# A change to a kernel

A Trainium2 kernel in Tile for eight cores. Each change is traced through the code before it is run; then its result is given, and at the end why.

## The inputs

From the reference program:

~~~python
D_MODEL = 1024
BATCH = 1
SEQ = 1024
DEPTH = 2
N_MIXERS = 2
N_CONV_LAYERS = (DEPTH + 1) // 2
N_ATTN_LAYERS = DEPTH // 2
WIDTH = D_MODEL
N_PROJ = 4
CONV_K = 3
N_DIFF_HEADS = 8
HEAD_DIM = 64
V_DIM = 2 * HEAD_DIM
N_MAPS = 2 * N_DIFF_HEADS
NUM_BUCKETS = 32
MAX_EXACT = NUM_BUCKETS // 2
REL_MAX_DIST = 128
Q_BLOCK = 128
RMS_EPS = 1e-6
kernel_name = "hybrid_shortconv_diffattn_trunk"
_drawn_inputs = setup_float32
def setup_float32(seed: int = 0) -> dict:
    key = jax.random.key(0)
    ks = jax.random.split(key, 13)
    f32 = jnp.float32
    x = jax.random.normal(ks[0], (BATCH, SEQ, D_MODEL), f32)
    norm_g = 1.0 + 0.02 * jax.random.normal(ks[1], (DEPTH, D_MODEL), f32)
    w_in = jax.random.normal(ks[2], (DEPTH, D_MODEL, N_PROJ * WIDTH), f32) * D_MODEL ** -0.5
    w_out = jax.random.normal(ks[3], (DEPTH, WIDTH, D_MODEL), f32) * WIDTH ** -0.5
    conv_w = jax.random.normal(ks[4], (N_CONV_LAYERS, WIDTH, CONV_K), f32) * CONV_K ** -0.5
    lambda_q1 = 0.1 * jax.random.normal(ks[5], (N_ATTN_LAYERS, HEAD_DIM), f32)
    lambda_k1 = 0.1 * jax.random.normal(ks[6], (N_ATTN_LAYERS, HEAD_DIM), f32)
    lambda_q2 = 0.1 * jax.random.normal(ks[7], (N_ATTN_LAYERS, HEAD_DIM), f32)
    lambda_k2 = 0.1 * jax.random.normal(ks[8], (N_ATTN_LAYERS, HEAD_DIM), f32)
    subln_g = 1.0 + 0.02 * jax.random.normal(ks[9], (N_ATTN_LAYERS, V_DIM), f32)
    rel_bias = 0.5 * jax.random.normal(ks[10], (NUM_BUCKETS, N_MAPS), f32)
    final_g = 1.0 + 0.02 * jax.random.normal(ks[11], (D_MODEL,), f32)
    return {"x": x, "norm_g": norm_g, "w_in": w_in, "w_out": w_out, "conv_w": conv_w,
            "lambda_q1": lambda_q1, "lambda_k1": lambda_k1, "lambda_q2": lambda_q2,
            "lambda_k2": lambda_k2, "subln_g": subln_g, "rel_bias": rel_bias,
            "final_g": final_g}
def setup_float32(seed=0):
    import zlib
    import numpy as np
    out = dict(_drawn_inputs(seed))
    spreads = {}
    factors = {'lambda_q1': 64.0,
     'lambda_q2': 3.051,
     'lambda_k2': 4.731,
     'subln_g': 21.768,
     'final_g': 8.003}
    for name, (base, spread) in spreads.items():
        noise = np.random.default_rng([zlib.crc32(name.encode()), seed]).standard_normal(out[name].shape)
        drawn = base * np.exp(spread * noise) if base else spread * noise
        out[name] = __import__('jax').numpy.asarray(drawn.astype(out[name].dtype))
    for name, factor in factors.items():
        out[name] = (out[name] * factor).astype(out[name].dtype)
    return out
def setup_inputs():
    return {k: jnp.asarray(v).astype(jnp.bfloat16) for k, v in setup_float32(0).items()}
~~~

## The kernel

This version passes the check below.

~~~python
import math
import ml_dtypes
import numpy as np
import concourse.bass as bass
from concourse import mybir
A = mybir.AluOpType
AF = mybir.ActivationFunctionType
AX = mybir.AxisListType.X
BF = mybir.dt.bfloat16
F32 = mybir.dt.float32
W8 = ("core_a", "core_b", "hbm")
CHUNKS = ((0, 4), (4, 8))
NT = 8
EPS = 1e-6
LAMBDA_INIT = 0.8 - 0.6 * math.exp(-0.3)
MASK = -1e30
SYNC = mybir.DependencyInfo(mybir.DependencyClass.Sync, mybir.DependencyReason.DATA)
def input_shard_spec():
    return {
        "x": (None, None, W8),
        "conv_w": (None, W8, None),
        "rel_bias": (None, W8),
    }
def _bucket(d):
    d = np.asarray(d, np.int64)
    ds = np.maximum(d, 1).astype(np.float32)
    large = 16 + (np.log(ds / np.float32(16)) / np.float32(math.log(8)) * np.float32(16)).astype(np.int32)
    return np.where(d < 16, d, np.minimum(large, 31))
def _onehots():
    oh = np.zeros((33, 2, 384), np.float32)
    for x in range(383):
        for j, d in ((0, 255 - x), (1, x - 127)):
            if d < 0:
                oh[32, j, x] = 1.0
            else:
                oh[int(_bucket(d)), j, x] += 1.0
                oh[31, j, x] -= 1.0
    return oh.reshape(33, 768)
def kernel(tc, ins, outs):
    nc = tc.nc
    out = outs[0]
    G = [list(range(8))]
    PE, DVE, ACT, POOL, SP = nc.tensor, nc.vector, nc.scalar, nc.gpsimd, nc.sync
    C = len(CHUNKS)
    eye = np.eye(128, dtype=np.float32)
    cst = nc.inline_tensor(np.concatenate([eye, eye[::-1]], 1).astype(ml_dtypes.bfloat16), name="cst")
    ohs = nc.inline_tensor(_onehots().astype(ml_dtypes.bfloat16), name="ohs")
    scr = nc.dram_tensor("bias_scr", [2, 768], BF)
    ET = mybir.EngineType
    with tc.sbuf_pool(name="sb", bufs=1) as sb, tc.sbuf_pool(name="wk", bufs=2) as wk, \
            tc.psum_pool(name="mm", bufs=2) as pmm, tc.psum_pool(name="s", bufs=3) as ps2:
        def mm_tile(name):
            return pmm.tile([128, 512], F32, name=name, tag="mm")
        def pair_tile(name):
            return ps2.tile([128, 1024], F32, name=name, tag="s")
        xs = [sb.tile([128, 4, 128], BF, name=f"xs{c}") for c in range(2)]
        def load_xs(c):
            SP.dma_start(out=xs[c][:], in_=ins["x"][0, c * 512:(c + 1) * 512].rearrange("(t p) d -> p t d", p=128))
        cs = sb.tile([128, 2, 128], BF, name="cs")
        cw = sb.tile([128, 3], BF, name="cw")
        ng = sb.tile([128, 1], BF, name="ng")
        load_xs(0)
        ACT.dma_start(out=cs[:], in_=cst[:].rearrange("p (a b) -> p a b", a=2))
        ident, flip = cs[:, 0], cs[:, 1]
        pid = SP.partition_id()
        wi = [sb.tile([128, 4, 8, 128], BF, name=f"wi{l}") for l in range(2)]
        wo = [sb.tile([128, 8, 1024], BF, name=f"wo{l}") for l in range(2)]
        def load_wi(l, g):
            wv = ins["w_in"][l].rearrange("(k p) (g c) -> p g k c", p=128, g=4)
            return SP.dma_start(out=wi[l][:, g], in_=wv[:, g, :, bass.ds(pid * 128, 128)])
        def load_wo(l, j):
            wv = ins["w_out"][l].rearrange("(r p) d -> p r d", p=128)
            return SP.dma_start(out=wo[l][:, 2 * j:2 * j + 2], in_=wv[:, 2 * j:2 * j + 2])
        def after(ins_, dep):
            tc.add_manual_dep(ins_.ins, dep.ins.name, SYNC, reason="pace the load")
            return ins_
        SP.dma_start(out=ng[:], in_=ins["norm_g"][0, bass.ds(pid * 128, 128)].unsqueeze(1))
        load_xs(1)
        load_wi(0, 1)
        ones = sb.tile([128, 512], BF, name="ones")
        DVE.memset(ones[:], 1.0)
        onesd = sb.tile([8, 1], F32, name="onesd")
        DVE.memset(onesd[:], 1.0 / 1024.0)
        mhalf = sb.tile([128, 8], F32, name="mhalf")
        DVE.memset(mhalf[:], -0.5)
        rb = sb.tile([33, 2], BF, name="rb")
        DVE.memset(rb[32:33, :], MASK)
        v0 = sb.tile([128, 2 + NT * 128], BF, name="v0")
        DVE.memset(v0[:, 0:2], 0.0)
        def shared(name, shape, dt=BF):
            return [sb.tile(shape, dt, name=f"{name}{c}") for c in range(2)]
        xall0 = shared("xall0_", [128, 8, 512])
        pall = shared("pall", [8, 512], F32)
        yall = [shared(f"yall{l}_", [128, 8, 64]) for l in range(2)]
        xres = shared("xres", [128, 8, 64])
        xall1 = shared("xall1_", [128, 8, 512])
        fall = shared("fall", [128, 8, 512])
        allbufs = [t[:] for grp in (xall0, pall, xres, *yall, xall1, fall) for t in grp]
        x1b = shared("x1b", [128, 512])
        qT = sb.tile([128, NT * 128], BF, name="qT")
        kT = sb.tile([128, NT * 128], BF, name="kT")
        szT = sb.tile([128, NT * 128], BF, name="szT")
        va = sb.tile([128, NT, 128], BF, name="va")
        y1 = shared("y1", [128, 512])
        hk = sb.tile([128, 2, 256], BF, name="hk")
        nlam = sb.tile([128, 1], F32, name="nlam")
        with tc.collective(replica_groups=G, shared_outs=allbufs, sems=14) as cc, \
                tc.manual_schedule(engines={ET.PE, ET.DVE, ET.Activation, ET.Pool}):
            sems = iter(cc.sems)
            def allgather(dst, src, rows=False):
                s = next(sems)
                pat = "R p f -> S (R p) f" if rows else "R p f -> S p R f"
                inc = cc.remote_dma_broadcast_einops(dst, src, remote_sem=s, repeat=pat)
                cc.wait_inc(s, inc, acquire=[dst])
            def alltoall(dst, src):
                s = next(sems)
                inc = cc.remote_dma_broadcast_einops(dst, src.rearrange("p (s f) -> p s f", s=8), remote_sem=s,
                                                     rearrange="R P S F -> S P R F")
                cc.wait_inc(s, inc, acquire=[dst])
            def warm(n):
                pw = mm_tile("warm")
                for _ in range(n):
                    PE.matmul(pw[:], lhsT=ones[:, 0:128], rhs=ones[:], start=True, stop=True)
            marks = {}
            def x_stage(c):
                ps = mm_tile("xt")
                for t in range(4):
                    PE.matmul(ps[:, t * 128:(t + 1) * 128], lhsT=xs[c][:, t], rhs=ident, start=True, stop=True)
                if c == 0:
                    DVE.tensor_copy(ngf[:], ng[:])
                xg = wk.tile([128, 512], BF, name="xg")
                marks["xg", c] = DVE.tensor_scalar(out=xg[:], in0=ps[:], scalar1=ngf[:, 0:1], scalar2=None, op0=A.mult)
                sq = wk.tile([128, 512], BF, name="sq")
                ACT.activation(out=sq[:], in_=ps[:], func=AF.Square)
                allgather(xall0[c][:], xg[:])
                xT = wk.tile([128, 512], BF, name="xT")
                return ps, sq, xT
            def x_rows(c, ps_x, sq, xT):
                pr = mm_tile("ssp")
                PE.matmul(pr[0:1, :], lhsT=ones[:, 0:1], rhs=sq[:], start=True, stop=True)
                ssr = wk.tile([1, 512], F32, name="ssr")
                ACT.activation(out=ssr[:], in_=pr[0:1, :], func=AF.Copy)
                allgather(pall[c][:], ssr[:], rows=True)
                ACT.activation(out=xT[:], in_=ps_x[:], func=AF.Copy)
            def norm_scales(c):
                pc = mm_tile("pc")
                for t in range(4):
                    PE.matmul(pc[:, t:t + 1], lhsT=pall[c][:, t * 128:(t + 1) * 128], rhs=onesd[:], start=True, stop=True)
                ms = wk.tile([128, 4], F32, name="ms")
                DVE.tensor_scalar(out=ms[:], in0=pc[:, 0:4], scalar1=EPS, scalar2=None, op0=A.add)
                rc = wk.tile([128, 4], F32, name="rc")
                POOL.tensor_tensor(out=rc[:], in0=ms[:], in1=mhalf[:, 0:4], op=A.pow)
                dg = wk.tile([128, 4, 128], BF, name="dg")
                DVE.tensor_tensor(out=dg[:], in0=ident.unsqueeze(1).to_broadcast([128, 4, 128]),
                                  in1=rc[:].unsqueeze(2).to_broadcast([128, 4, 128]), op=A.mult)
                return dg
            def norm_bcast(dg):
                pr = mm_tile("pr")
                PE.matmul(pr[:], lhsT=ones[:, 0:128], rhs=dg[:].rearrange("p t f -> p (t f)"), start=True, stop=True)
                rb2 = wk.tile([128, 512], BF, name="rbc2")
                ACT.activation(out=rb2[:], in_=pr[:], func=AF.Square)
                rb1 = wk.tile([128, 512], BF, name="rbc")
                ACT.activation(out=rb1[:], in_=pr[:], func=AF.Copy)
                return rb1, rb2
            def gate0(g, c, dst, ks=range(8)):
                for k in ks:
                    m = PE.matmul(dst, lhsT=wi[0][:, g, k], rhs=xall0[c][:, k], start=(k == 0), stop=(k == 7))
                return m
            L0 = [{}, {}]
            def l0_cu(c):
                s = L0[c]
                cu = s["cu"] = pair_tile("cu")
                marks["c", c] = gate0(1, c, cu[:, 0:512])
                marks["u", c] = gate0(2, c, cu[:, 512:1024])
            def l0_z(c):
                s = L0[c]
                zb = s["zb"] = pair_tile("zb")
                dg = norm_scales(c)
                gate0(3, c, zb[:, 0:512], range(0, 4))
                r, r2 = norm_bcast(dg)
                marks["z", c] = gate0(3, c, zb[:, 0:512], range(4, 8))
                cu = s["cu"]
                c1 = wk.tile([128, 512], BF, name="c1")
                DVE.tensor_tensor(out=c1[:], in0=cu[:, 0:512], in1=r2[:], op=A.mult)
                o = 2 + c * 512
                DVE.tensor_tensor(out=v0[:, o:o + 512], in0=cu[:, 512:1024], in1=c1[:], op=A.mult)
                z1 = wk.tile([128, 512], BF, name="z1")
                DVE.tensor_tensor(out=z1[:], in0=zb[:, 0:512], in1=r[:], op=A.mult)
                th = wk.tile([128, 512], BF, name="th")
                ACT.activation(out=th[:], in_=z1[:], func=AF.Tanh, scale=0.5)
                zr = wk.tile([128, 512], BF, name="zr")
                DVE.tensor_tensor(out=zr[:], in0=z1[:], in1=r[:], op=A.mult)
                t1r = s["t1r"] = wk.tile([128, 512], BF, name="t1r")
                DVE.scalar_tensor_tensor(out=t1r[:], in0=th[:], scalar=1.0, in1=zr[:], op0=A.add, op1=A.mult)
            def l0_conv(c):
                s = L0[c]
                cv = mm_tile("cv")
                o = c * 512
                for j in range(3):
                    PE.matmul(cv[:], lhsT=cdiag[:, j], rhs=v0[:, o + j:o + j + 512], start=(j == 0), stop=(j == 2))
                m = s["m"] = wk.tile([128, 512], BF, name="m")
                DVE.tensor_tensor(out=m[:], in0=cv[:], in1=s["t1r"][:], op=A.mult)
            def l0_b(c, ks):
                marks["b", c] = gate0(0, c, L0[c]["zb"][:, 512:1024], ks)
            def l0_y(c):
                s = L0[c]
                y = wk.tile([128, 512], BF, name="y0")
                DVE.tensor_tensor(out=y[:], in0=s["zb"][:, 512:1024], in1=s["m"][:], op=A.mult)
                alltoall(yall[0][c][:], y[:])
            def out_mm(l, c):
                ps = mm_tile("o")
                if l == 0:
                    for j in range(4):
                        for h in range(2):
                            PE.matmul(ps[h * 64:(h + 1) * 64, j * 128:(j + 1) * 128], lhsT=xres[c][:, h * 4 + j], rhs=ident,
                                      start=(j == 0), stop=False)
                else:
                    PE.matmul(ps[:], lhsT=ident, rhs=x1b[c][:], start=True, stop=False)
                for k in range(8):
                    for h in range(2):
                        PE.matmul(ps[h * 64:(h + 1) * 64, :], lhsT=yall[l][c][:, k], rhs=wo[l][:, k, h * 512:(h + 1) * 512],
                                  start=False, stop=(k == 7))
                sq = wk.tile([128, 512], BF, name="osq")
                ss = wk.tile([128, 1], F32, name="oss")
                ACT.activation(out=sq[:], in_=ps[:], func=AF.Square, accum_out=ss[:])
                return ps, ss
            def own_rsqrt(ss):
                pf = mm_tile("pf")
                PE.matmul(pf[:, 0:1], lhsT=fold[:], rhs=ss[:], start=True, stop=True)
                ms = wk.tile([128, 1], F32, name="oms")
                DVE.tensor_scalar(out=ms[:], in0=pf[:, 0:1], scalar1=EPS, scalar2=None, op0=A.add)
                r = wk.tile([128, 1], F32, name="orn")
                POOL.tensor_tensor(out=r[:], in0=ms[:], in1=mhalf[:, 0:1], op=A.pow)
                return r
            def x1_copy(c, ps):
                DVE.tensor_copy(x1b[c][:], ps[:])
            def x1_diag(r):
                dg = wk.tile([128, 128], BF, name="odg")
                DVE.tensor_scalar(out=dg[:], in0=ident, scalar1=r[:, 0:1], scalar2=None, op0=A.mult)
                return dg
            def x1_send(c, dg):
                pt = mm_tile("x1t")
                for j in range(4):
                    PE.matmul(pt[:, j * 128:(j + 1) * 128], lhsT=x1b[c][:, j * 128:(j + 1) * 128], rhs=dg[:], start=True, stop=True)
                xg = wk.tile([128, 8, 64], BF, name="xg1")
                marks["xg1", c] = DVE.tensor_tensor(out=xg[:].rearrange("p (h j) f -> p j h f", h=2),
                                                    in0=pt[:].rearrange("p (j h f) -> p j h f", j=4, h=2),
                                                    in1=g1[:].rearrange("p (h j) -> p j h", h=2).unsqueeze(3).to_broadcast([128, 4, 2, 64]),
                                                    op=A.mult)
                allgather(xall1[c][:], xg[:].rearrange("p k f -> p (k f)"))
            def gate1(g, c, dst, ks=range(8)):
                xv = xall1[c][:].rearrange("p r (k f) -> p r k f", k=8)
                d = dst.rearrange("p (r f) -> p r f", r=8)
                for k in ks:
                    m = PE.matmul(d, lhsT=wi[1][:, g, k], rhs=xv[:, :, k], start=(k == 0), stop=(k == 7))
                return m
            L1 = [{}, {}]
            def q_gate(c, ks):
                if 0 in ks:
                    L1[c]["qk"] = pair_tile("qk")
                gate1(0, c, L1[c]["qk"][:, 0:512], ks)
                if 7 in ks:
                    ACT.activation(out=qT[:, c * 512:(c + 1) * 512], in_=L1[c]["qk"][:, 0:512], func=AF.Copy, scale=0.125)
            def k_gate(c):
                gate1(1, c, L1[c]["qk"][:, 512:1024])
                DVE.tensor_copy(kT[:, c * 512:(c + 1) * 512], L1[c]["qk"][:, 512:1024])
            def v_gate(c):
                pv = L1[c]["vz"] = pair_tile("vz")
                for t in range(4):
                    for k in range(8):
                        for h in range(2):
                            PE.matmul(pv[h * 64:(h + 1) * 64, t * 128:(t + 1) * 128],
                                      lhsT=xall1[c][:, 2 * t + h, k * 64:(k + 1) * 64], rhs=wi[1][:, 2, k],
                                      start=(k == 0), stop=(k == 7))
                ACT.activation(out=va[:, 4 * c:4 * c + 4], in_=pv[:, 0:512].rearrange("p (t f) -> p t f", t=4), func=AF.Copy)
            def z_gate(c):
                pz = L1[c]["vz"][:, 512:1024]
                marks["z1", c] = gate1(3, c, pz)
                th = wk.tile([128, 512], BF, name="th1")
                ACT.activation(out=th[:], in_=pz, func=AF.Tanh, scale=0.5)
                DVE.scalar_tensor_tensor(out=szT[:, c * 512:(c + 1) * 512], in0=th[:], scalar=1.0, in1=pz, op0=A.add, op1=A.mult)
            AT = [{} for _ in range(NT)]
            def S(t):
                s = AT[t]
                kw = (t + 1) * 128
                sp = [pair_tile("sp") for m in range(2)]
                for b0 in range(0, kw, 512):
                    b1 = min(b0 + 512, kw)
                    lo = max(b0, (t - 1) * 128)
                    for m in range(2):
                        p = slice(m * 64, m * 64 + 64)
                        PE.matmul(sp[m][:, b0:b1], lhsT=qT[p, t * 128:(t + 1) * 128], rhs=kT[p, b0:b1], start=True, stop=(lo >= b1))
                    if lo < b1:
                        h0 = lo - (t - 1) * 128
                        for m in range(2):
                            PE.matmul(sp[m][:, lo:b1], lhsT=flip, rhs=hk[:, m, h0:h0 + b1 - lo], start=False, stop=True)
                nm = wk.tile([128, 2], F32, name="nm", bufs=4)
                sm = wk.tile([128, 2], F32, name="sm", bufs=4)
                ps = []
                for m in range(2):
                    DVE.tensor_reduce(out=nm[:, m:m + 1], in_=sp[m][:, :kw], axis=AX, op=A.max, negate=True)
                    p = wk.tile([128, 1024], BF, name=f"p{m}", bufs=3)
                    ACT.activation(out=p[:, :kw], in_=sp[m][:, :kw], func=AF.Exp, bias=nm[:, m:m + 1], accum_out=sm[:, m:m + 1])
                    ps.append(p)
                s["p"], s["sm"] = ps, sm
            def C(t):
                s = AT[t]
                kw = (t + 1) * 128
                rr = s["rr"] = wk.tile([128, 2], F32, name="rr", bufs=4)
                DVE.reciprocal(rr[:], s["sm"][:])
                cf = wk.tile([128, 1], F32, name="cf", bufs=4)
                DVE.scalar_tensor_tensor(out=cf[:], in0=rr[:, 1:2], scalar=nlam[:, 0:1], in1=s["sm"][:, 0:1], op0=A.mult, op1=A.mult)
                p1 = s["p"][1]
                DVE.tensor_scalar(out=p1[:, :kw], in0=p1[:, :kw], scalar1=cf[:, 0:1], scalar2=None, op0=A.mult)
            def T(t):
                s = AT[t]
                p0, p1 = s["p"]
                aT = s["aT"] = wk.tile([128, 1024], BF, name="aT")
                for b in range(0, t + 1, 4):
                    n = min(4, t + 1 - b)
                    pa = mm_tile("pa")
                    for i in range(n):
                        d, sl = pa[:, i * 128:(i + 1) * 128], slice((b + i) * 128, (b + i + 1) * 128)
                        PE.matmul(d, lhsT=p0[:, sl], rhs=ident, start=True, stop=False)
                        PE.matmul(d, lhsT=p1[:, sl], rhs=ident, start=False, stop=True)
                    ACT.activation(out=aT[:, b * 128:(b + n) * 128], in_=pa[:, 0:n * 128], func=AF.Copy)
            def V(t):
                s = AT[t]
                po = mm_tile("po")
                for k in range(t + 1):
                    PE.matmul(po[:, 0:128], lhsT=s["aT"][:, k * 128:(k + 1) * 128], rhs=va[:, k], start=(k == 0), stop=(k == t))
                jk = wk.tile([128, 128], BF, name="jk")
                ss = wk.tile([128, 1], F32, name="ass", bufs=4)
                ACT.activation(out=jk[:], in_=po[:, 0:128], func=AF.Square, scale=s["rr"][:, 0:1], accum_out=ss[:])
                ms = wk.tile([128, 1], F32, name="ams", bufs=4)
                DVE.tensor_scalar(out=ms[:], in0=ss[:], scalar1=1.0 / 128.0, scalar2=EPS, op0=A.mult, op1=A.add)
                rn = wk.tile([128, 1], F32, name="arn", bufs=4)
                POOL.tensor_tensor(out=rn[:], in0=ms[:], in1=mhalf[:, 0:1], op=A.pow)
                ob = s["ob"] = wk.tile([128, 128], BF, name="ob", bufs=4)
                DVE.tensor_scalar(out=ob[:], in0=po[:, 0:128], scalar1=s["rr"][:, 0:1], scalar2=rn[:, 0:1], op0=A.mult, op1=A.mult)
            def F(t):
                pt = pmm.tile([128, 1024], BF, name="ot", tag="mm")
                PE.transpose(pt[:, 0:128], AT[t]["ob"][:], ident)
                c, i = divmod(t, 4)
                DVE.scalar_tensor_tensor(out=y1[c][:, i * 128:(i + 1) * 128], in0=pt[:, 0:128], scalar=sgf[:, 0:1],
                                         in1=szT[:, t * 128:(t + 1) * 128], op0=A.mult, op1=A.mult)
            def finish(c, ps, r):
                fo = wk.tile([128, 512], BF, name="fo")
                DVE.scalar_tensor_tensor(out=fo[:], in0=ps[:], scalar=r[:, 0:1], in1=fgp[:], op0=A.mult, op1=A.mult)
                allgather(fall[c][:], fo[:])
                for h in range(2):
                    eng = SP if h == 0 else ACT
                    eng.dma_start(out=out[0, c * 512:(c + 1) * 512, h * 512:(h + 1) * 512].rearrange("(r p) d -> p r d", r=8),
                                  in_=fall[c][h * 64:(h + 1) * 64])
            ngf = sb.tile([128, 1], F32, name="ngf")
            warm(7)
            xst = [x_stage(0)]
            x_rows(0, *xst[0])
            xst.append(x_stage(1))
            x_rows(1, *xst[1])
            for c in range(2):
                alltoall(xres[c][:], xst[c][2][:])
            after(load_wi(0, 2), marks["xg", 0])
            after(load_wi(0, 3), marks["xg", 0])
            after(load_wi(0, 0), marks["xg", 0])
            SP.dma_start(out=cw[:], in_=ins["conv_w"][0])
            id2 = sb.tile([128, 64], BF, name="id2")
            DVE.tensor_tensor(out=id2[:], in0=ident[:, 0:64], in1=ident[:, 64:128], op=A.add)
            fold = sb.tile([128, 128], F32, name="fold")
            for h in range(2):
                DVE.tensor_scalar(out=fold[:, h * 64:(h + 1) * 64], in0=id2[:], scalar1=1.0 / 1024.0, scalar2=None, op0=A.mult)
            cdiag = sb.tile([128, 3, 128], BF, name="cdiag")
            cwf = sb.tile([128, 3], F32, name="cwf")
            DVE.tensor_scalar(out=cwf[:], in0=cw[:], scalar1=0.5, scalar2=None, op0=A.mult)
            for j in range(3):
                DVE.tensor_scalar(out=cdiag[:, j], in0=ident, scalar1=cwf[:, j:j + 1], scalar2=None, op0=A.mult)
            warm(14)
            l0_cu(0)
            l0_z(0)
            for j in range(4):
                after(load_wo(0, j), marks["c", 0])
            l0_conv(0)
            l0_b(0, range(8))
            l0_y(0)
            oh = sb.tile([33, 768], BF, name="oh")
            lam4 = sb.tile([128, 4, 64], BF, name="lam4")
            sg = sb.tile([128, 1], BF, name="sg")
            fgp = sb.tile([128, 512], BF, name="fgp")
            g8 = sb.tile([8, 128], BF, name="g8")
            after(SP.dma_start(out=g8[:], in_=ins["norm_g"][1].rearrange("(k p) -> k p", k=8)), marks["z", 0])
            SP.dma_start(out=oh[:], in_=ohs[:])
            SP.dma_start(out=rb[0:32, :], in_=ins["rel_bias"][:, :])
            SP.dma_start(out=sg[:], in_=ins["subln_g"].rearrange("o d -> d o"))
            for i, n in enumerate(("lambda_q1", "lambda_k1", "lambda_q2", "lambda_k2")):
                SP.dma_start(out=lam4[:, i], in_=ins[n][:, :].to_broadcast([128, 64]))
            for h in range(2):
                SP.dma_start(out=fgp[h * 64:(h + 1) * 64], in_=ins["final_g"][h * 512:(h + 1) * 512].unsqueeze(0).to_broadcast([64, 512]))
            l0_cu(1)
            l0_z(1)
            for g in (0, 1):
                after(load_wi(1, g), marks["u", 1])
            o0 = out_mm(0, 0)
            x1_copy(0, o0[0])
            l0_conv(1)
            l0_b(1, range(0, 4))
            r = own_rsqrt(o0[1])
            l0_b(1, range(4, 8))
            l0_y(1)
            dg = x1_diag(r)
            pg = mm_tile("pg")
            PE.matmul(pg[:, 0:8], lhsT=g8[:], rhs=ident[0:8, 0:8], start=True, stop=True)
            g1 = sb.tile([128, 8], F32, name="g1")
            DVE.tensor_copy(g1[:], pg[:, 0:8])
            x1_send(0, dg)
            for g in (2, 3):
                after(load_wi(1, g), marks["xg1", 0])
            pb = mm_tile("pb")
            gs = wk.tile([2, 384], BF, name="gs")
            PE.matmul(pb[0:2, 0:384], lhsT=rb[:], rhs=oh[:, 0:384], start=True, stop=True)
            DVE.tensor_copy(gs[:], pb[0:2, 0:384])
            SP.dma_start(out=scr[:, 0:384], in_=gs[:])
            for m in range(2):
                SP.dma_start(out=hk[:, m], in_=bass.AP(tensor=scr, offset=m * 768, ap=[[1, 128], [1, 256]]))
            pr = wk.tile([128, 2, 64], F32, name="lpr")
            DVE.tensor_tensor(out=pr[:], in0=lam4[:, 0:4:2], in1=lam4[:, 1:4:2], op=A.mult)
            ls = wk.tile([128, 2], F32, name="ls")
            DVE.reduce_sum(out=ls[:], in_=pr[:], axis=AX)
            le = wk.tile([128, 2], F32, name="le")
            ACT.activation(out=le[:], in_=ls[:], func=AF.Exp)
            DVE.scalar_tensor_tensor(out=nlam[:], in0=le[:, 1:2], scalar=-LAMBDA_INIT, in1=le[:, 0:1], op0=A.add, op1=A.subtract)
            sgf = sb.tile([128, 1], F32, name="sgf")
            DVE.tensor_scalar(out=sgf[:], in0=sg[:], scalar1=0.5 * (1.0 - LAMBDA_INIT), scalar2=None, op0=A.mult)
            o0 = out_mm(0, 1)
            x1_copy(1, o0[0])
            q_gate(0, range(0, 4))
            r = own_rsqrt(o0[1])
            dg = x1_diag(r)
            q_gate(0, range(4, 8))
            k_gate(0)
            x1_send(1, dg)
            for j in range(4):
                after(load_wo(1, j), marks["xg1", 1])
            S(0)
            v_gate(0)
            S(1)
            C(0)
            z_gate(0)
            T(0)
            S(2)
            C(1)
            V(0)
            T(1)
            S(3)
            C(2)
            F(0)
            V(1)
            T(2)
            q_gate(1, range(8))
            C(3)
            F(1)
            V(2)
            T(3)
            k_gate(1)
            S(7)
            F(2)
            V(3)
            v_gate(1)
            S(6)
            F(3)
            alltoall(yall[1][0][:], y1[0][:])
            C(7)
            z_gate(1)
            T(7)
            S(5)
            C(6)
            V(7)
            T(6)
            F(7)
            o1 = out_mm(1, 0)
            r = own_rsqrt(o1[1])
            S(4)
            C(5)
            V(6)
            finish(0, o1[0], r)
            T(5)
            C(4)
            F(6)
            V(5)
            T(4)
            F(5)
            V(4)
            F(4)
            alltoall(yall[1][1][:], y1[1][:])
            o1 = out_mm(1, 1)
            r = own_rsqrt(o1[1])
            finish(1, o1[0], r)
~~~

## The check

Each version is built for the chip and then run in the instruction-level simulator with its race detector on. The run must end, and the outputs must be finite and agree with the reference within bounds. A version can fail by a data race, a semaphore race, a deadlock, NaN or inf, wrong values, a read of memory that it has not written, or a refusal by the build. The simulator fills memory that was never written with NaN and refuses most reads of bytes that still belong to an earlier tile. Tile gives a tile its slot at its first write; tiles of one tag take their slots in the order in which the code first writes them, while other ready work may be reordered; a deadlock over slots is found when the kernel is built.

## Change 1, to the kernel above

~~~diff
--- before.py
+++ after.py
@@ -76,7 +76,7 @@
             return ins_
         SP.dma_start(out=ng[:], in_=ins["norm_g"][0, bass.ds(pid * 128, 128)].unsqueeze(1))
         load_xs(1)
-        load_wi(0, 1)
+        load_wi(0, 3)
         ones = sb.tile([128, 512], BF, name="ones")
         DVE.memset(ones[:], 1.0)
         onesd = sb.tile([8, 1], F32, name="onesd")
@@ -117,13 +117,13 @@
                 inc = cc.remote_dma_broadcast_einops(dst, src.rearrange("p (s f) -> p s f", s=8), remote_sem=s,
                                                      rearrange="R P S F -> S P R F")
                 cc.wait_inc(s, inc, acquire=[dst])
-            def warm(n):
-                pw = mm_tile("warm")
+            def warm(dst, n):
                 for _ in range(n):
-                    PE.matmul(pw[:], lhsT=ones[:, 0:128], rhs=ones[:], start=True, stop=True)
+                    PE.matmul(dst, lhsT=ones[:, 0:128], rhs=ones[:, 0:dst.free_size()], start=True, stop=True)
             marks = {}
-            def x_stage(c):
+            def x_stage(c, fill):
                 ps = mm_tile("xt")
+                warm(ps[:], fill)
                 for t in range(4):
                     PE.matmul(ps[:, t * 128:(t + 1) * 128], lhsT=xs[c][:, t], rhs=ident, start=True, stop=True)
                 if c == 0:
@@ -132,16 +132,18 @@
                 marks["xg", c] = DVE.tensor_scalar(out=xg[:], in0=ps[:], scalar1=ngf[:, 0:1], scalar2=None, op0=A.mult)
                 sq = wk.tile([128, 512], BF, name="sq")
                 ACT.activation(out=sq[:], in_=ps[:], func=AF.Square)
-                allgather(xall0[c][:], xg[:])
-                xT = wk.tile([128, 512], BF, name="xT")
-                return ps, sq, xT
-            def x_rows(c, ps_x, sq, xT):
+                return ps, sq, xg
+            def x_rows(c, sq, fill):
                 pr = mm_tile("ssp")
+                warm(pr[:], fill)
                 PE.matmul(pr[0:1, :], lhsT=ones[:, 0:1], rhs=sq[:], start=True, stop=True)
                 ssr = wk.tile([1, 512], F32, name="ssr")
-                ACT.activation(out=ssr[:], in_=pr[0:1, :], func=AF.Copy)
-                allgather(pall[c][:], ssr[:], rows=True)
-                ACT.activation(out=xT[:], in_=ps_x[:], func=AF.Copy)
+                marks["row", c] = ACT.activation(out=ssr[:], in_=pr[0:1, :], func=AF.Copy)
+                return ssr
+            def x_keep(c, ps):
+                xT = wk.tile([128, 512], BF, name="xT")
+                ACT.activation(out=xT[:], in_=ps[:], func=AF.Copy)
+                return xT
             def norm_scales(c):
                 pc = mm_tile("pc")
                 for t in range(4):
@@ -157,37 +159,38 @@
             def norm_bcast(dg):
                 pr = mm_tile("pr")
                 PE.matmul(pr[:], lhsT=ones[:, 0:128], rhs=dg[:].rearrange("p t f -> p (t f)"), start=True, stop=True)
+                rb1 = wk.tile([128, 512], BF, name="rbc")
+                ACT.activation(out=rb1[:], in_=pr[:], func=AF.Copy)
                 rb2 = wk.tile([128, 512], BF, name="rbc2")
                 ACT.activation(out=rb2[:], in_=pr[:], func=AF.Square)
-                rb1 = wk.tile([128, 512], BF, name="rbc")
-                ACT.activation(out=rb1[:], in_=pr[:], func=AF.Copy)
                 return rb1, rb2
             def gate0(g, c, dst, ks=range(8)):
                 for k in ks:
                     m = PE.matmul(dst, lhsT=wi[0][:, g, k], rhs=xall0[c][:, k], start=(k == 0), stop=(k == 7))
                 return m
             L0 = [{}, {}]
+            def l0_z(c, fill=0):
+                s = L0[c]
+                s["zc"] = pair_tile("zc")
+                warm(s["zc"][:, 0:512], fill)
+                marks["z", c] = gate0(3, c, s["zc"][:, 0:512])
+                s["dg"] = norm_scales(c)
             def l0_cu(c):
                 s = L0[c]
-                cu = s["cu"] = pair_tile("cu")
-                marks["c", c] = gate0(1, c, cu[:, 0:512])
-                marks["u", c] = gate0(2, c, cu[:, 512:1024])
-            def l0_z(c):
-                s = L0[c]
-                zb = s["zb"] = pair_tile("zb")
-                dg = norm_scales(c)
-                gate0(3, c, zb[:, 0:512], range(0, 4))
-                r, r2 = norm_bcast(dg)
-                marks["z", c] = gate0(3, c, zb[:, 0:512], range(4, 8))
-                cu = s["cu"]
-                c1 = wk.tile([128, 512], BF, name="c1")
-                DVE.tensor_tensor(out=c1[:], in0=cu[:, 0:512], in1=r2[:], op=A.mult)
-                o = 2 + c * 512
-                DVE.tensor_tensor(out=v0[:, o:o + 512], in0=cu[:, 512:1024], in1=c1[:], op=A.mult)
+                zc = s["zc"]
+                ub = s["ub"] = pair_tile("ub")
+                marks["c", c] = gate0(1, c, zc[:, 512:1024])
+                gate0(2, c, ub[:, 0:512], range(0, 4))
+                r, r2 = norm_bcast(s["dg"])
                 z1 = wk.tile([128, 512], BF, name="z1")
-                DVE.tensor_tensor(out=z1[:], in0=zb[:, 0:512], in1=r[:], op=A.mult)
+                DVE.tensor_tensor(out=z1[:], in0=zc[:, 0:512], in1=r[:], op=A.mult)
                 th = wk.tile([128, 512], BF, name="th")
                 ACT.activation(out=th[:], in_=z1[:], func=AF.Tanh, scale=0.5)
+                c1 = wk.tile([128, 512], BF, name="c1")
+                DVE.tensor_tensor(out=c1[:], in0=zc[:, 512:1024], in1=r2[:], op=A.mult)
+                marks["u", c] = gate0(2, c, ub[:, 0:512], range(4, 8))
+                o = 2 + c * 512
+                DVE.tensor_tensor(out=v0[:, o:o + 512], in0=ub[:, 0:512], in1=c1[:], op=A.mult)
                 zr = wk.tile([128, 512], BF, name="zr")
                 DVE.tensor_tensor(out=zr[:], in0=z1[:], in1=r[:], op=A.mult)
                 t1r = s["t1r"] = wk.tile([128, 512], BF, name="t1r")
@@ -201,14 +204,15 @@
                 m = s["m"] = wk.tile([128, 512], BF, name="m")
                 DVE.tensor_tensor(out=m[:], in0=cv[:], in1=s["t1r"][:], op=A.mult)
             def l0_b(c, ks):
-                marks["b", c] = gate0(0, c, L0[c]["zb"][:, 512:1024], ks)
+                marks["b", c] = gate0(0, c, L0[c]["ub"][:, 512:1024], ks)
             def l0_y(c):
                 s = L0[c]
                 y = wk.tile([128, 512], BF, name="y0")
-                DVE.tensor_tensor(out=y[:], in0=s["zb"][:, 512:1024], in1=s["m"][:], op=A.mult)
+                DVE.tensor_tensor(out=y[:], in0=s["ub"][:, 512:1024], in1=s["m"][:], op=A.mult)
                 alltoall(yall[0][c][:], y[:])
-            def out_mm(l, c):
-                ps = mm_tile("o")
+            def out_mm(l, c, fill=0):
+                ps = mm_tile("o") if l == 0 else pair_tile("o")[:, 0:512]
+                warm(ps[:, 0:512], fill)
                 if l == 0:
                     for j in range(4):
                         for h in range(2):
@@ -257,15 +261,16 @@
             L1 = [{}, {}]
             def q_gate(c, ks):
                 if 0 in ks:
-                    L1[c]["qk"] = pair_tile("qk")
-                gate1(0, c, L1[c]["qk"][:, 0:512], ks)
+                    L1[c]["q"] = mm_tile("q")
+                gate1(0, c, L1[c]["q"][:], ks)
                 if 7 in ks:
-                    ACT.activation(out=qT[:, c * 512:(c + 1) * 512], in_=L1[c]["qk"][:, 0:512], func=AF.Copy, scale=0.125)
+                    ACT.activation(out=qT[:, c * 512:(c + 1) * 512], in_=L1[c]["q"][:], func=AF.Copy, scale=0.125)
             def k_gate(c):
-                gate1(1, c, L1[c]["qk"][:, 512:1024])
-                DVE.tensor_copy(kT[:, c * 512:(c + 1) * 512], L1[c]["qk"][:, 512:1024])
+                pk = mm_tile("k")
+                gate1(1, c, pk[:])
+                DVE.tensor_copy(kT[:, c * 512:(c + 1) * 512], pk[:])
             def v_gate(c):
-                pv = L1[c]["vz"] = pair_tile("vz")
+                pv = mm_tile("v")
                 for t in range(4):
                     for k in range(8):
                         for h in range(2):
@@ -274,11 +279,11 @@
                                       start=(k == 0), stop=(k == 7))
                 ACT.activation(out=va[:, 4 * c:4 * c + 4], in_=pv[:, 0:512].rearrange("p (t f) -> p t f", t=4), func=AF.Copy)
             def z_gate(c):
-                pz = L1[c]["vz"][:, 512:1024]
-                marks["z1", c] = gate1(3, c, pz)
+                pz = mm_tile("z")
+                gate1(3, c, pz[:])
                 th = wk.tile([128, 512], BF, name="th1")
-                ACT.activation(out=th[:], in_=pz, func=AF.Tanh, scale=0.5)
-                DVE.scalar_tensor_tensor(out=szT[:, c * 512:(c + 1) * 512], in0=th[:], scalar=1.0, in1=pz, op0=A.add, op1=A.mult)
+                ACT.activation(out=th[:], in_=pz[:], func=AF.Tanh, scale=0.5)
+                DVE.scalar_tensor_tensor(out=szT[:, c * 512:(c + 1) * 512], in0=th[:], scalar=1.0, in1=pz[:], op0=A.add, op1=A.mult)
             AT = [{} for _ in range(NT)]
             def S(t):
                 s = AT[t]
@@ -294,15 +299,17 @@
                         h0 = lo - (t - 1) * 128
                         for m in range(2):
                             PE.matmul(sp[m][:, lo:b1], lhsT=flip, rhs=hk[:, m, h0:h0 + b1 - lo], start=False, stop=True)
-                nm = wk.tile([128, 2], F32, name="nm", bufs=4)
-                sm = wk.tile([128, 2], F32, name="sm", bufs=4)
-                ps = []
-                for m in range(2):
-                    DVE.tensor_reduce(out=nm[:, m:m + 1], in_=sp[m][:, :kw], axis=AX, op=A.max, negate=True)
-                    p = wk.tile([128, 1024], BF, name=f"p{m}", bufs=3)
-                    ACT.activation(out=p[:, :kw], in_=sp[m][:, :kw], func=AF.Exp, bias=nm[:, m:m + 1], accum_out=sm[:, m:m + 1])
-                    ps.append(p)
-                s["p"], s["sm"] = ps, sm
+                s["sp"] = sp
+                s["nm"] = wk.tile([128, 2], F32, name="nm", bufs=4)
+                s["sm"] = wk.tile([128, 2], F32, name="sm", bufs=4)
+                s["p"] = [None, None]
+            def M(t, m):
+                s = AT[t]
+                kw = (t + 1) * 128
+                nm = s["nm"][:, m:m + 1]
+                DVE.tensor_reduce(out=nm, in_=s["sp"][m][:, :kw], axis=AX, op=A.max, negate=True)
+                p = s["p"][m] = wk.tile([128, 1024], BF, name=f"p{m}", bufs=3)
+                ACT.activation(out=p[:, :kw], in_=s["sp"][m][:, :kw], func=AF.Exp, bias=nm, accum_out=s["sm"][:, m:m + 1])
             def C(t):
                 s = AT[t]
                 kw = (t + 1) * 128
@@ -332,12 +339,18 @@
                 jk = wk.tile([128, 128], BF, name="jk")
                 ss = wk.tile([128, 1], F32, name="ass", bufs=4)
                 ACT.activation(out=jk[:], in_=po[:, 0:128], func=AF.Square, scale=s["rr"][:, 0:1], accum_out=ss[:])
+                s["ss"], s["po"] = ss, po
+            def N(t):
+                s = AT[t]
                 ms = wk.tile([128, 1], F32, name="ams", bufs=4)
-                DVE.tensor_scalar(out=ms[:], in0=ss[:], scalar1=1.0 / 128.0, scalar2=EPS, op0=A.mult, op1=A.add)
+                DVE.tensor_scalar(out=ms[:], in0=s["ss"][:], scalar1=1.0 / 128.0, scalar2=EPS, op0=A.mult, op1=A.add)
                 rn = wk.tile([128, 1], F32, name="arn", bufs=4)
                 POOL.tensor_tensor(out=rn[:], in0=ms[:], in1=mhalf[:, 0:1], op=A.pow)
+                s["rn"] = rn
+            def O(t):
+                s = AT[t]
                 ob = s["ob"] = wk.tile([128, 128], BF, name="ob", bufs=4)
-                DVE.tensor_scalar(out=ob[:], in0=po[:, 0:128], scalar1=s["rr"][:, 0:1], scalar2=rn[:, 0:1], op0=A.mult, op1=A.mult)
+                DVE.tensor_scalar(out=ob[:], in0=s["po"][:, 0:128], scalar1=s["rr"][:, 0:1], scalar2=s["rn"][:, 0:1], op0=A.mult, op1=A.mult)
             def F(t):
                 pt = pmm.tile([128, 1024], BF, name="ot", tag="mm")
                 PE.transpose(pt[:, 0:128], AT[t]["ob"][:], ident)
@@ -349,45 +362,49 @@
                 DVE.scalar_tensor_tensor(out=fo[:], in0=ps[:], scalar=r[:, 0:1], in1=fgp[:], op0=A.mult, op1=A.mult)
                 allgather(fall[c][:], fo[:])
                 for h in range(2):
-                    eng = SP if h == 0 else ACT
-                    eng.dma_start(out=out[0, c * 512:(c + 1) * 512, h * 512:(h + 1) * 512].rearrange("(r p) d -> p r d", r=8),
+                    SP.dma_start(out=out[0, c * 512:(c + 1) * 512, h * 512:(h + 1) * 512].rearrange("(r p) d -> p r d", r=8),
                                   in_=fall[c][h * 64:(h + 1) * 64])
             ngf = sb.tile([128, 1], F32, name="ngf")
-            warm(7)
-            xst = [x_stage(0)]
-            x_rows(0, *xst[0])
-            xst.append(x_stage(1))
-            x_rows(1, *xst[1])
-            for c in range(2):
-                alltoall(xres[c][:], xst[c][2][:])
-            after(load_wi(0, 2), marks["xg", 0])
-            after(load_wi(0, 3), marks["xg", 0])
-            after(load_wi(0, 0), marks["xg", 0])
-            SP.dma_start(out=cw[:], in_=ins["conv_w"][0])
+            psA, sqA, xgA = x_stage(0, 7)
+            allgather(xall0[0][:], xgA[:])
+            after(load_wi(0, 1), marks["xg", 0])
+            rowA = x_rows(0, sqA, 2)
+            allgather(pall[0][:], rowA[:], rows=True)
+            after(load_wi(0, 2), marks["row", 0])
+            after(load_wi(0, 0), marks["row", 0])
+            psB, sqB, xgB = x_stage(1, 1)
+            allgather(xall0[1][:], xgB[:])
+            xTA = x_keep(0, psA)
+            rowB = x_rows(1, sqB, 3)
+            allgather(pall[1][:], rowB[:], rows=True)
+            xTB = x_keep(1, psB)
+            alltoall(xres[0][:], xTA[:])
+            alltoall(xres[1][:], xTB[:])
+            after(SP.dma_start(out=cw[:], in_=ins["conv_w"][0]), marks["row", 1])
+            for j in range(4):
+                after(load_wo(0, j), marks["row", 1])
+            fold = sb.tile([128, 128], F32, name="fold")
             id2 = sb.tile([128, 64], BF, name="id2")
             DVE.tensor_tensor(out=id2[:], in0=ident[:, 0:64], in1=ident[:, 64:128], op=A.add)
-            fold = sb.tile([128, 128], F32, name="fold")
             for h in range(2):
                 DVE.tensor_scalar(out=fold[:, h * 64:(h + 1) * 64], in0=id2[:], scalar1=1.0 / 1024.0, scalar2=None, op0=A.mult)
+            l0_z(0, 2)
             cdiag = sb.tile([128, 3, 128], BF, name="cdiag")
             cwf = sb.tile([128, 3], F32, name="cwf")
+            l0_cu(0)
             DVE.tensor_scalar(out=cwf[:], in0=cw[:], scalar1=0.5, scalar2=None, op0=A.mult)
             for j in range(3):
                 DVE.tensor_scalar(out=cdiag[:, j], in0=ident, scalar1=cwf[:, j:j + 1], scalar2=None, op0=A.mult)
-            warm(14)
-            l0_cu(0)
-            l0_z(0)
-            for j in range(4):
-                after(load_wo(0, j), marks["c", 0])
+            l0_b(0, range(0, 6))
             l0_conv(0)
-            l0_b(0, range(8))
+            l0_b(0, range(6, 8))
             l0_y(0)
             oh = sb.tile([33, 768], BF, name="oh")
             lam4 = sb.tile([128, 4, 64], BF, name="lam4")
             sg = sb.tile([128, 1], BF, name="sg")
             fgp = sb.tile([128, 512], BF, name="fgp")
             g8 = sb.tile([8, 128], BF, name="g8")
-            after(SP.dma_start(out=g8[:], in_=ins["norm_g"][1].rearrange("(k p) -> k p", k=8)), marks["z", 0])
+            SP.dma_start(out=g8[:], in_=ins["norm_g"][1].rearrange("(k p) -> k p", k=8))
             SP.dma_start(out=oh[:], in_=ohs[:])
             SP.dma_start(out=rb[0:32, :], in_=ins["rel_bias"][:, :])
             SP.dma_start(out=sg[:], in_=ins["subln_g"].rearrange("o d -> d o"))
@@ -395,10 +412,10 @@
                 SP.dma_start(out=lam4[:, i], in_=ins[n][:, :].to_broadcast([128, 64]))
             for h in range(2):
                 SP.dma_start(out=fgp[h * 64:(h + 1) * 64], in_=ins["final_g"][h * 512:(h + 1) * 512].unsqueeze(0).to_broadcast([64, 512]))
+            for g in (0, 1):
+                after(load_wi(1, g), marks["z", 1] if ("z", 1) in marks else marks["b", 0])
+            l0_z(1)
             l0_cu(1)
-            l0_z(1)
-            for g in (0, 1):
-                after(load_wi(1, g), marks["u", 1])
             o0 = out_mm(0, 0)
             x1_copy(0, o0[0])
             l0_conv(1)
@@ -430,67 +447,60 @@
             DVE.scalar_tensor_tensor(out=nlam[:], in0=le[:, 1:2], scalar=-LAMBDA_INIT, in1=le[:, 0:1], op0=A.add, op1=A.subtract)
             sgf = sb.tile([128, 1], F32, name="sgf")
             DVE.tensor_scalar(out=sgf[:], in0=sg[:], scalar1=0.5 * (1.0 - LAMBDA_INIT), scalar2=None, op0=A.mult)
-            o0 = out_mm(0, 1)
+            o0 = out_mm(0, 1, 4)
             x1_copy(1, o0[0])
             q_gate(0, range(0, 4))
             r = own_rsqrt(o0[1])
             dg = x1_diag(r)
             q_gate(0, range(4, 8))
-            k_gate(0)
             x1_send(1, dg)
             for j in range(4):
                 after(load_wo(1, j), marks["xg1", 1])
-            S(0)
+            k_gate(0)
             v_gate(0)
-            S(1)
-            C(0)
+            S(0); M(0, 0); M(0, 1)
             z_gate(0)
-            T(0)
-            S(2)
-            C(1)
-            V(0)
-            T(1)
-            S(3)
-            C(2)
-            F(0)
-            V(1)
-            T(2)
-            q_gate(1, range(8))
-            C(3)
-            F(1)
-            V(2)
-            T(3)
-            k_gate(1)
-            S(7)
-            F(2)
-            V(3)
-            v_gate(1)
-            S(6)
-            F(3)
+            def step(n, t, f, mid=(), after_T=(), end=()):
+                if n is not None:
+                    S(n)
+                    M(n, 0)
+                if t is not None:
+                    C(t)
+                if f is not None:
+                    N(f)
+                for x in mid:
+                    x()
+                if t is not None:
+                    T(t)
+                for x in after_T:
+                    x()
+                if n is not None:
+                    M(n, 1)
+                if f is not None:
+                    O(f)
+                    F(f)
+                if t is not None:
+                    V(t)
+                for x in end:
+                    x()
+            step(1, 0, None)
+            step(2, 1, 0)
+            step(3, 2, 1, end=[lambda: q_gate(1, range(8)), lambda: k_gate(1)])
+            step(7, 3, 2, mid=[lambda: v_gate(1)])
+            step(6, 7, 3, mid=[lambda: z_gate(1)], after_T=[])
             alltoall(yall[1][0][:], y1[0][:])
-            C(7)
-            z_gate(1)
-            T(7)
-            S(5)
-            C(6)
-            V(7)
-            T(6)
-            F(7)
-            o1 = out_mm(1, 0)
-            r = own_rsqrt(o1[1])
-            S(4)
-            C(5)
-            V(6)
-            finish(0, o1[0], r)
-            T(5)
-            C(4)
-            F(6)
-            V(5)
-            T(4)
-            F(5)
-            V(4)
-            F(4)
+            step(5, 6, 7)
+            fin = {}
+            def o1_start(c, fill=0):
+                fin[c] = out_mm(1, c, fill)
+            def o1_norm(c):
+                fin[c] = fin[c][0], own_rsqrt(fin[c][1])
+            step(4, 5, 6, after_T=[lambda: o1_start(0)])
+            o1_norm(0)
+            step(None, 4, 5)
+            finish(0, *fin[0])
+            N(4); O(4); F(4)
             alltoall(yall[1][1][:], y1[1][:])
-            o1 = out_mm(1, 1)
-            r = own_rsqrt(o1[1])
-            finish(1, o1[0], r)
+            o1_start(1, 8)
+            o1_norm(1)
+            finish(1, *fin[1])
~~~

### Trace

1. Hunks in order.
   - The first early weight load becomes `load_wi(0, 3)`.
   - `warm` takes a destination and a count, and slices `ones` by `dst.free_size()`.
   - `x_stage`, `x_rows` and new `x_keep` split the x preamble (tag mm; wk tags xg, sq, ssr, xT).
   - `norm_bcast` swaps its two ACT reads.
   - `l0_z` now comes before `l0_cu`; pair tiles become `zc` (z, c) and `ub` (u, b).
   - `out_mm` takes a fill, and for layer 1 uses half of a pair tile.
   - q, k, v, z gates of layer 1 move from pair tiles to mm tiles.
   - `S` loses its softmax to `M(t, m)`; `V` loses its tail to `N` and `O`.
   - Output DMAs all go on SP; loads get other marks; the attention order becomes `step`.

2. Preamble slots. mm has two one-bank slots.
   - xt0 takes A. ssp0 takes B and is released by the `marks["row", c]` ACT read. xt1 takes B.
   - ssp1 needs A, whose last reader is `x_keep(0, psA)`. That call stands before `x_rows(1, sqB, 3)`.
   - ACT order is sqA, rowA, sqB, xTA, rowB, xTB, and each waits only on earlier PE and DVE work. No cycle.
   - pc, the next mm tile, can take the slot that rowB frees.

3. Does a warm write disturb the accumulation that follows it?
   - In `x_stage` every quarter has `start=True`, so the real product overwrites.
   - In `x_rows` only row 0 is read, and it is written by a starting matmul.
   - In `l0_z`, k=0 starts.
   - The delicate one is `out_mm(0, 1, 4)`: after four warm matmuls every bit of the bank is set, and `start=(j == 0)` covers only columns 0:128 while j=1..3 have `start=False`. The Trainium skill's PSUM page says that a first matmul clears the bits of the whole 2 KiB bank on the quadrants it writes. h=0 clears quadrants 0 and 1, h=1 clears 2 and 3. Columns 128:512 are then overwritten by j=1..3, and the k products add. Closed.
   - For layer 1 the identity matmul starts over all 512 columns.

4. Operands of `warm`. Each destination is [128, 512] fp32, one bank; `ones[:, 0:512]` exists and is memset before the first use. `pair_tile("o")[:, 0:512]` is sliced again as `ps[:, 0:512]`, `ps[:]` and `ps[h * 64:(h + 1) * 64, :]`, all valid on an access pattern. That `free_size` exists on it cannot be settled from the printed lines; nothing printed speaks against it.

5. Weights and loads. Gates read g=3, 1, 2, 0, and all four are loaded: 3 at once, 1 after xg 0, 2 and 0 after row 0. None of those marks depends on a weight.
   - `cw` and `load_wo(0, j)` wait on row 1, which depends on xs1 and the PE.
   - `cwf` is issued after `l0_cu(0)` and before `l0_conv(0)`, so `cdiag` has a writer before PE reads it.
   - `load_wi(1, g)` uses `marks["b", 0]`, since `("z", 1)` does not exist yet; `l0_b(0, ...)` has set it.

6. Layer 0 values. `zc[:, 0:512]` holds g=3 and goes to z1 with r. `zc[:, 512:1024]` holds g=1 and is multiplied by r2. `ub[:, 0:512]` holds g=2 and makes v0. `ub[:, 512:1024]` holds g=0 and makes y. The same products result.
   - The u chain is split 0..3 and 4..7 around `norm_bcast`, whose pr is in another bank. The b chain of chunk 0 is split 0..5 and 6..7 around cv, also another bank. No bits are cleared in between.
   - v0 is written after k=7 in the code, so the read covers the full sum.
   - Halves of a pair tile lie in different banks, so DVE on z beside PE on c does not collide.

7. Pair slots in layer 0: zc0 s0, ub0 s1, zc1 s2, ub1 s0 after z1 and c1 of chunk 0. All those readers stand earlier. S(0) takes the slots of ub0 and zc1.

8. Collectives. Calls to `next(sems)`: xall0 two, pall two, xres two, yall0 two, xall1 two, yall1 two, fall two: 14, matching `sems=14`. Each destination is its own buffer, and each semaphore is taken once. Source tags xg, ssr, xT, y0, xg1, fo have two tiles for two slots, so no source is recycled. The order is the same on all cores.

9. q in mm. o(0,1) takes one slot and q the other, held open across `own_rsqrt`. Does pf starve? o's readers, osq and `x1_copy(1, o0[0])`, are issued before pf, so pf gets o's slot. x1t then gets pf's or q's slot; `ms` and the qT copy both stand before `x1_send(1, dg)`. k, v and z each have their readers right behind them.

10. The new hold: po(t) lives from `V(t)` to `O(t)` in the next step, leaving one mm slot.
    - `step(2, 1, 0)`: po0 in one; pa(1) in the other, freed by the aT copy; `O(0)` frees po0; ot and po1 take the two.
    - `step(3, 2, 1)`: at the end po2 is held while q and then k use the remaining slot, each evacuated before the next.
    - `step(7, 3, 2)`: pv, then pa(3), through the one slot while po2 waits.
    - `step(6, 7, 3)`: pz, then two pa tiles for T(7), again serial; each ACT copy precedes the next need in ACT order.
    This would fail if slots simply alternated: k would ask for po2's slot. The previous version answers that: its o1 in mm was held until `finish(0, o1[0], r)` while pf and then po of `V(6)` were written, which alternation would have locked. Slots come from whatever is free. Closed.

11. Pair slots in attention. `S(n)` needs two of three; the previous step ended both `M` reads of its tiles before this `S`. In `step(4, 5, 6)` S(4) holds two, and `o1_start(0)` needs the third, whose readers `M(5, 0)` and `M(5, 1)` are issued already. o is held until `finish(0, *fin[0])`; no other pair tile is asked for before `o1_start(1, 8)`.

12. Order of values. `C(t)` needs both sums: `M(t, 1)` is in the preceding step, or before step 1 for t=0. `N(f)` reads ss from the preceding step's `V`. `O(f)` reads rr, bufs=4, two live. p tags have three slots, two live; aT has two, one or two live. T(7) to V(7) needs va 4..7 from `v_gate(1)` in the previous step. S(7) needs kT and qT chunk 1, made at the end of `step(3, 2, 1)`. F(7) needs szT from `z_gate(1)` one step earlier.

13. y1 coverage. F(0)..F(3) come before the first layer 1 alltoall; F(7), F(6), F(5), F(4) before the second. `o1_start(0)` comes after the first. Pow stays on POOL with SBUF operands only.

14. Output DMAs on SP read `fall[c]`, acquired by the collective; both go to disjoint column halves. Moving the queue changes no dependence.

15. Weighing. No read precedes its writer, no cycle over slots was found, and the numerics are kept. The riskiest new access is k in mm beside the held po2, closed by the readers that follow q and k at once and by free-slot allocation. The remaining doubt is the unprinted builder, `free_size` included. The forecast is a pass.

Verdict before the run: it passes the check (chance of passing: 83 in 100).

### Result

The version passed the check.

## Why change 1 passed

A near version deadlocked:

~~~text
concourse.bass_interp.DeadlockException: Deadlock detected!
Tile pf_1100 (needed by I-1101, InstMatmult from kernel.py::233) is waiting for a slot of tag 'mm' of pool 'mm' (bufs=2); all of that tag's slots are held by o_1061, po_1090.
If the tiles on a line above must be live at the same time, raise bufs= for their tag or give some of them another tag.
Core 0, ins I-1103, InstTensorScalarPtr from kernel.py::235 deadlocked waiting for instruction I-1101, InstMatmult from kernel.py::233 to complete in instruction I-1103
Core 0, ins I-1105, InstTensorTensor from kernel.py::237 deadlocked waiting for instruction I-1103, InstTensorScalarPtr from kernel.py::235 to complete in instruction I-1105
[cut]
~~~

From that version to this one:

~~~diff
--- before.py
+++ after.py
@@ -212,6 +212,6 @@
                 alltoall(yall[0][c][:], y[:])
             def out_mm(l, c, fill=0):
-                ps = mm_tile("o")
-                warm(ps[:], fill)
+                ps = mm_tile("o") if l == 0 else pair_tile("o")[:, 0:512]
+                warm(ps[:, 0:512], fill)
                 if l == 0:
                     for j in range(4):
~~~

The place most likely to break is `o1_norm(0)`. There the matmul into `pf` needs a slot of tag `mm` (two slots) while two other tiles are live. `po` of `V(5)`, the last tile of tag `mm` in `step(4, 5, 6)`, waits for `O(5)` in `step(None, 4, 5)`. The tile `o` of `o1_start(0)` waits for `finish(0, *fin[0])`, which itself needs the result of `pf`.

`pair_tile("o")[:, 0:512]` keeps `o` out of tag `mm`, so `po` and `pf` fit in two slots. The three slots of tag `s` suffice too: `S(4)` has two, both tiles of `S(5)` were read by `M(5, 0)` and `M(5, 1)`, and no other pair tile is first written before `o1_start(1, 8)`.

The near version used `mm_tile("o")`. Its message says `pf_1100` waits for tag `mm`, held by `o_1061` and `po_1090` (that of `V(5)`, the only `po` made between `o` and `pf`). Both releases come behind `pf`: a cycle found while building, so no program results. The message states the deciding rule: tiles live together need enough slots in their tag.

In the kernel before the change, `V` also held the reads of `po` that now sit in `O`, so a `po` was freed without any later step.

On a chip. No chip run of this version is shown, and a pass in the simulator leaves that open.

The trace in hindsight. The forecast was right. Step 11 decided the pair side: it gave `o` the third slot of tag `s` until `finish(0, *fin[0])`. Step 10 covered `po` held across steps, but traced the trips only up to `step(6, 7, 3)`; neither step counted `pf` of `o1_norm(0)` beside `po` of `V(5)`, a point where both slots of tag `mm` are taken. Step 15 named `k` beside `po2` as the riskiest access instead. Steps 4 and 10 rested on unprinted builder behaviour, `free_size` and slots taken from whatever is free; the pass settles that `free_size` works on these destinations and that the build found no slot cycle.

To carry over. When a change defers the last read of a PSUM tile to a later step, list at each following first write of that tag every tile whose release still lies ahead, and check that the count stays within `bufs`, above all where a release depends on the very tile being requested.
